# A change to a kernel

A Trainium2 kernel in Tile. Each change is traced through the code before it is run; then its result is given, and at the end why.

## The inputs

From the reference program:

~~~python
D_MODEL = 1024
BATCH = 1
SEQ = 256
DEPTH = 2
GRID_W = 64
CTX_LEN = 256
MLA_HEADS = 8
QK_NOPE = 64
QK_ROPE = 32
V_HEAD = 64
Q_LORA = 384
KV_LORA = 256
ROPE_BASE = 10000.0
Q_BLOCK = 128
MLA_SCALE = (QK_NOPE + QK_ROPE) ** -0.5
MLSTM_HEADS = 4
MQK = 64
MV = 128
CHUNK = 64
FGATE_BIAS_LO = 3.0
FGATE_BIAS_HI = 6.0
N_GROUPS = 4
EXPERTS_PER_GROUP = 8
N_EXPERTS = N_GROUPS * EXPERTS_PER_GROUP
TOP_K_IN_GROUP = 2
D_EXPERT = 256
DEEPNORM_ALPHA = (2 * DEPTH) ** 0.25
DEEPNORM_BETA = (8 * DEPTH) ** -0.25
LN_EPS = 1e-6
IN_SIZES = (Q_LORA, KV_LORA + QK_ROPE, MLSTM_HEADS * MQK, MLSTM_HEADS * MQK,
            MLSTM_HEADS * MV, MLSTM_HEADS * MV, 4 * MLSTM_HEADS, 2 * D_MODEL)
D_IN = sum(IN_SIZES)
F32 = jnp.float32
kernel_name = 'hybrid_mla_mlstm_hmoe_dit'
_drawn_inputs = setup_inputs
def setup_inputs(seed: int = 0) -> dict:
    key = jax.random.key(seed)
    ks = iter(jax.random.split(key, 40))
    L, D = DEPTH, D_MODEL
    def nrm(shape, scale):
        return jax.random.normal(next(ks), shape, F32) * scale
    def gain(shape):
        return 1.0 + nrm(shape, 0.05)
    fg = jnp.linspace(FGATE_BIAS_LO, FGATE_BIAS_HI, MLSTM_HEADS, dtype=F32)
    b_gates = jnp.concatenate([nrm((L, MLSTM_HEADS), 0.1), fg + nrm((L, MLSTM_HEADS), 0.1),
                               nrm((L, MLSTM_HEADS), 0.1), fg + nrm((L, MLSTM_HEADS), 0.1)], axis=-1)
    return {
        'x': nrm((BATCH, SEQ, D), 1.0),
        'c': nrm((BATCH, D), 1.0),
        'ctx': nrm((BATCH, CTX_LEN, D), 1.0),
        'c_ctx': nrm((D,), 1.0),
        'w_ada': nrm((L, D, 6 * D), D ** -0.5),
        'b_ada': nrm((L, 6 * D), 0.1),
        'w_in': nrm((L, D, D_IN), D ** -0.5),
        'b_gates': b_gates,
        'w_uq': nrm((L, Q_LORA, MLA_HEADS * (QK_NOPE + QK_ROPE)), Q_LORA ** -0.5),
        'w_uk': nrm((L, KV_LORA, MLA_HEADS * QK_NOPE), KV_LORA ** -0.5),
        'w_uv': nrm((L, KV_LORA, MLA_HEADS * V_HEAD), KV_LORA ** -0.5),
        'g_qn': gain((L, Q_LORA)),
        'g_kvn': gain((L, KV_LORA)),
        'g_mh': gain((L, MLSTM_HEADS * MV)),
        'w_bo_mla': nrm((L, MLA_HEADS * V_HEAD, D), (MLA_HEADS * V_HEAD) ** -0.5 * DEEPNORM_BETA),
        'w_bo_mlstm': nrm((L, MLSTM_HEADS * MV, D), (MLSTM_HEADS * MV) ** -0.5 * DEEPNORM_BETA),
        'w_out': nrm((L, D, D), D ** -0.5 * DEEPNORM_BETA),
        'ln1_g': gain((L, D)),
        'ln1_b': nrm((L, D), 0.02),
        'w_rg': nrm((L, D, N_GROUPS), D ** -0.5),
        'b_rg': nrm((L, N_GROUPS), 0.01),
        'w_re': nrm((L, D, N_EXPERTS), D ** -0.5),
        'b_re': nrm((L, N_EXPERTS), 0.01),
        'w_e_gate': nrm((L, N_EXPERTS, D, D_EXPERT), D ** -0.5),
        'w_e_up': nrm((L, N_EXPERTS, D, D_EXPERT), D ** -0.5),
        'w_e_down': nrm((L, N_EXPERTS, D_EXPERT, D), D_EXPERT ** -0.5 * DEEPNORM_BETA),
        'ln2_g': gain((L, D)),
        'ln2_b': nrm((L, D), 0.02),
    }
def setup_inputs(seed=0):
    import zlib
    import numpy as np
    out = dict(_drawn_inputs(seed))
    spreads = {}
    factors = {'w_uq': 2.898,
     'w_uk': 3.654,
     'g_qn': 8.0,
     'g_kvn': 8.0,
     'g_mh': 7.329,
     'b_rg': 4.593,
     'b_re': 3.996}
    for name, (base, spread) in spreads.items():
        noise = np.random.default_rng([zlib.crc32(name.encode()), seed]).standard_normal(out[name].shape)
        drawn = base * np.exp(spread * noise) if base else spread * noise
        out[name] = __import__('jax').numpy.asarray(drawn.astype(out[name].dtype))
    for name, factor in factors.items():
        out[name] = (out[name] * factor).astype(out[name].dtype)
    return out
~~~

## The kernel

This version passes the check below. Parts that the changes do not touch are left out, as marked.

~~~python
import math
from contextlib import ExitStack
import numpy as np
import concourse.bass as bass
import concourse.tile as tile
from concourse import mybir
F32 = mybir.dt.float32
F32R = mybir.dt.float32r
BF16 = mybir.dt.bfloat16
I32 = mybir.dt.int32
AF = mybir.ActivationFunctionType
OP = mybir.AluOpType
AX = mybir.AxisListType
D = 1024
NCTX = 256
T = 512
NT = 4
L = 2
DIN = 4272
E = 32
EPS = 1e-6
ALPHA = (2 * L) ** 0.25
# ... lines 23 to 25 left out
NSTAT = 2048
# ... lines 27 to 62 left out
INS = ["x", "c", "ctx", "c_ctx", "w_ada", "b_ada", "w_in", "b_gates", "w_uq", "w_uk", "w_uv", "g_qn", "g_kvn",
# ... lines 64 to 71 left out
class Kern:
    NW = 4
    NU = 40
    NST = 12
    NPM = 4
    UW = 516
    def __init__(self, tc, I, out, dbg=None, stop=None):
        self.tc, self.nc, self.I, self.out = tc, tc.nc, I, out
# ... lines 80 to 86 left out
    def u(self, dt=F32, name="u"):
        return self.mp.tile([128, self.UW], dt, tag="u", name=name, bufs=self.NU)[:, 0:512]
    def st(self, dt=F32, name="st"):
        return self.cp.tile([128, 512], dt, tag="st", name=name, bufs=self.NST)
    def pm(self, dt=F32, name="pm"):
        return self.cp.tile([128, 512], dt, tag="pm", name=name, bufs=self.NPM)
    def sm(self, shape, name, dt=F32, bufs=3):
        return self.cur.tile(shape, dt, tag="sm_" + name, name=name, bufs=bufs)
    def ps(self, kind="g", dt=F32):
        return self.pp.tile([128, 512], dt, tag="ps_" + kind, name="ps_" + kind, bufs=self.PSB[kind])
    def w(self, name="w"):
        if self.half is None:
            t = self.wp.tile([128, 2048], F32, tag="W", name=name, bufs=self.NW)
# ... lines 100 to 110 left out
        return self.wp.tile([128, 2048], F32, tag="W", name=name, bufs=self.NW)
    def w2(self, name="w2"):
        return self.ep.tile([128, 2048], F32, tag="W2", name=name, bufs=self.NW2)
    def rsqrt(self, out, v, name):
        self.newton(out, v, self.sm(list(v.shape), name + "_ra"))
    def newton(self, out, v, a):
        nc = self.nc
        nc.vector.tensor_scalar(out.bitcast(I32), v.bitcast(I32), -0.5, GUESS, op0=OP.mult, op1=OP.add)
        for _ in range(3):
            if v.shape[1] == 1:
                nc.vector.tensor_scalar(a, out, v, out, op0=OP.mult, op1=OP.mult)
            else:
                nc.vector.tensor_tensor(out=a, in0=out, in1=out, op=OP.mult)
                nc.vector.tensor_tensor(out=a, in0=a, in1=v, op=OP.mult)
            nc.vector.scalar_tensor_tensor(out, a, -1.5, out, op0=OP.add, op1=OP.mult)
    def sub(self, out, a, b):
# ... lines 127 to 133 stand in the diff
        pn = src.shape[0]
        hi, lo = self.pair(n, name, weights)
        def view(t):
            v = t[0:pn]
            if len(src.shape) == 3:
# ... lines 139 to 145 stand in the diff
        if n <= 256:
            a = new(F32R, name)
            return a[:, 0:n], a[:, 256:256 + n]
        return [new(F32R, name + c)[:, 0:n] for c in "hl"]
    def split_ps(self, src, hi, lo):
        self.nc.scalar.activation(hi, src, AF.Copy)
        self.nc.vector.tensor_tensor(out=lo, in0=src, in1=hi.bitcast(F32), op=OP.subtract)
    def mm3(self, out, terms):
        n = len(terms)
        for i, (ah, al, bh, bl) in enumerate(terms):
            self.nc.tensor.matmul(out, lhsT=ah, rhs=bh, start=(i == 0), stop=False)
            self.nc.tensor.matmul(out, lhsT=ah, rhs=bl, start=False, stop=False)
            self.nc.tensor.matmul(out, lhsT=al, rhs=bh, start=False, stop=(i == n - 1))
    def ln_stats(self, xs, eps=EPS):
        nc = self.nc
        n = len(xs)
        mv, r, v, a = (self.ss_tile([128, 4 if nm == "mv" else 2], nm) for nm in ("mv", "r", "v", "a"))
        mv = mv.rearrange("p (t c) -> p t c", c=2)
        for i, x in enumerate(xs):
            st = self.ss_tile([128, 2, 6], "st")
            for h in range(2):
                nc.vector.bn_stats(st[:, h], x[:, h * 512:(h + 1) * 512])
            nc.vector.bn_aggr(mv[:, i], st)
        for i in range(n):
            c = slice(i, i + 1)
            nc.vector.tensor_scalar(v[:, c], mv[:, i, 1:2], eps, 0.5, op0=OP.add, op1=OP.mult)
            self.newton(r[:, c], v[:, c], a[:, c])
        return [(mv[:, i, 0:1], r[:, i:i + 1]) for i in range(n)]
    def ln_scale(self, x):
        (mean, r), = self.ln_stats([x])
        nb = self.ss_tile([128, 1], "nb")
        self.nc.vector.scalar_tensor_tensor(nb, mean, -1.0, r, op0=OP.mult, op1=OP.mult)
        return r, nb
    def ss_tile(self, shape, name):
        return self.cp.tile(shape, F32, tag="ln_" + name, name="ln_" + name, bufs=5)
    def affine(self, dst, src, mean, r, g, b, fast):
        nc = self.nc
        if not fast:
            nb = self.ss_tile([128, 1], "nb")
            nc.vector.scalar_tensor_tensor(nb, mean, -1.0, r, op0=OP.mult, op1=OP.mult)
        for h in range(2):
            d, x = dst[h], src[h]
            if fast:
                nc.vector.scalar_tensor_tensor(d, x, mean, g[h], op0=OP.subtract, op1=OP.mult)
                nc.vector.scalar_tensor_tensor(d, d, r, b[h], op0=OP.mult, op1=OP.add)
            else:
                nc.scalar.activation(d, x, AF.Identity, scale=r, bias=nb)
                nc.gpsimd.tensor_tensor(out=d, in0=d, in1=g[h], op=OP.mult)
                nc.vector.tensor_tensor(out=d, in0=d, in1=b[h], op=OP.add)
    def router_weights(self, l):
        nc, I = self.nc, self.I
        self.wr = wr = self.cp.tile([128, 8, 36], F32, tag="wr", name="wr", bufs=1)
        self.br = self.cp.tile([128, 36], F32, tag="br", name="br", bufs=1)
        for o, w, nm in ((0, 4, "rg"), (4, 32, "re")):
            for t, src in ((wr[:, :, o:o + w], I["w_" + nm][l].rearrange("(k p) n -> p k n", p=128)),
                           (self.br[:, o:o + w], I["b_" + nm][l].partition_broadcast(128))):
                self.tc.keep_in_program_order(nc.sync.dma_start(out=t, in_=src))
        self.lgt = self.cp.tile([128, NT, 36], F32, tag="lgt", name="lgt", bufs=1)
    def logits(self, ts, out):
        nc = self.nc
        for t in ts:
            hT = []
            for g in range(2):
                p = self.ps("ta"[t % 2])
# ... lines 210 to 212 left out
                nc.scalar.activation(hT[g], p, AF.Copy)
# ... lines 214 to 216 left out
    def rows_of(self, src, name, new):
        res = []
        for h in range(2):
            t = new(name=name)
            self.nc.sync.dma_start(out=t, in_=src[h * 512:(h + 1) * 512].partition_broadcast(128))
# ... lines 222 to 227 left out
    def run(self):
        tc, nc, I = self.tc, self.nc, self.I
        with ExitStack() as ctx:
            self.cp = ctx.enter_context(tc.tile_pool(name="const", bufs=1))
            self.wp = ctx.enter_context(tc.tile_pool(name="wslots", bufs=self.NW))
            self.dp = ctx.enter_context(tc.tile_pool(name="dram", bufs=1, space=bass.MemoryType.DRAM))
            self.cur = self.cp
            self.setup()
            for l in range(L):
                self.l = l
                self.PSB = {"g": 2, "a": 3, "t": 2, "d": 1}
                self.half, self.wi = None, -1
                self.NU = 34 if l == L - 1 else 40
                with tc.tile_pool(name=f"mix{l}", bufs=1, reuse_waits="tile") as self.mp, \
                        tc.tile_pool(name=f"psx{l}", bufs=1, space=bass.MemoryType.PSUM, reuse_waits="tile") as self.pp:
                    self.cur = self.mp
                    self.mixer(l)
                if self.stop == f"mix{l}":
                    return
                self.PSB = {"g": 1, "a": 2, "t": 2, "d": 3}
                self.NW2 = 9 if l == L - 1 else 7
                self.spare = [self.X01] if l == L - 1 else []
                with tc.tile_pool(name=f"moe{l}", bufs=1, reuse_waits="tile") as self.ep, \
                        tc.tile_pool(name=f"psm{l}", bufs=1, space=bass.MemoryType.PSUM, reuse_waits="tile") as self.pp:
                    self.cur = self.ep
                    self.moe(l)
                if self.stop == f"moe{l}":
                    return
    def setup(self):
        nc, I = self.nc, self.I
        cst = self.cst = self.cp.tile([128, N_CST - C_CAPF], F32, name="cst")
        self.X01 = self.cp.tile([128, 2 * D], F32, name="X01")
        self.X = [self.X01[:, t * D:(t + 1) * D] if t < 2 else self.cp.tile([128, D], F32, name=f"X{t}") for t in range(NT)]
        self.cr = self.cp.tile([128, 2, 8], F32, name="cr")
        nc.sync.dma_start(out=self.cr[:, 0], in_=I["c_ctx"].rearrange("(p k) -> p k", k=8))
        nc.sync.dma_start(out=self.cr[:, 1], in_=I["c"].rearrange("o (p k) -> p (o k)", k=8))
        for t in range(NT):
            src = I["ctx"] if t < 2 else I["x"]
            nc.scalar.dma_start(out=self.X[t], in_=src[0, (t % 2) * 128:(t % 2) * 128 + 128, :])
            if t == 0:
                self.ident = self.cp.tile([128, 128], F32, name="ident")
                nc.scalar.dma_start(out=self.ident, in_=I["cst"][:, C_ID:C_ID + 128])
        self.capf = cst[:, C_CAPF - C_CAPF:C_CAPF - C_CAPF + 128]
        self.capb = cst[:, C_CAPB - C_CAPF:C_CAPB - C_CAPF + 128]
        self.misc = cst[:, C_MISC - C_CAPF:C_MISC - C_CAPF + N_MISC]
        self.identr = self.cp.tile([64, 64], F32R, name="identr")
        nc.scalar.activation(self.identr, self.ident[0:64, 0:64], AF.Copy)
        self.sT = self.cp.tile([128, 8, 32], F32, name="sT")
        nc.gpsimd.memset(self.sT, 0.0)
        th = self.sm([128, 2, 8], "th")
        nc.scalar.activation(th, self.cr, AF.Tanh, scale=0.5)
        nc.vector.scalar_tensor_tensor(th, th, 1.0, self.cr, op0=OP.add, op1=OP.mult)
# ... lines 280 to 285 stand in the diff
        self.onesb = self.cp.tile([128, 128], BF16, name="onesb")
        nc.vector.memset(self.onesb, 1.0)
        self.zr = self.zeros[0:64].to_broadcast([64, 512])
        self.small = []
        for l in range(L):
            bg, gq, gk = (self.cp.tile([128, w], F32, name=f"{nm}{l}") for nm, w in (("bg", 16), ("gq", 3), ("gk", 2)))
            self.bcast(bg, I["b_gates"][l])
            nc.gpsimd.dma_start(out=gq, in_=I["g_qn"][l].rearrange("(k p) -> p k", p=128))
            nc.gpsimd.dma_start(out=gk, in_=I["g_kvn"][l].rearrange("(k p) -> p k", p=128))
            self.small.append((bg, gq, gk))
        self.ss = [self.cp.tile([128, 2, 2, 8], F32, name=f"ss{l}") for l in range(L)]
    def ada(self, l, g, late=False):
        nc, I = self.nc, self.I
        wv = I["w_ada"][l].rearrange("(p k) n -> k p n", k=8)
        ps = self.ps("d")
        def bias():
# ... lines 302 to 308 stand in the diff
        for kb in range(8):
            if late:
                t = self.wm("wada")
                wt = self.halves2(t)
            else:
                wt = [self.w("wada") for c in range(2)]
            for c in range(2):
                d = nc.sync.dma_start(out=wt[c], in_=wv[kb][:, g * 2048 + c * 1024:g * 2048 + c * 1024 + 1024])
                if late:
                    self.tc.keep_in_program_order(d)
            for c in range(4):
                nc.tensor.matmul(ps[32 * c:32 * c + 32], lhsT=self.sT[:, kb],
                                 rhs=wt[c // 2][:, (c % 2) * 512:(c % 2) * 512 + 512],
                                 start=(kb == 0), stop=(kb == 7))
            if kb < 7:
                yield
        bt = bias() if bt is None else bt
        nc.vector.tensor_tensor(out=bt, in0=ps, in1=bt, op=OP.add)
        if g == 0:
            self.ada_cols(l, bt)
        for r in range(2):
            dst = self.ada_d[l][r:r + 1, g * 2048:g * 2048 + 2048].rearrange("o (c n) -> (o c) n", c=4)
            (nc.gpsimd if l else nc.sync).dma_start(out=dst, in_=bt[r:128:32])
        yield
    def ada_cols(self, l, o):
        nc = self.nc
        p = self.ps("t")
# ... lines 336 to 342 left out
    def ada_row(self, l, r, w):
        return self.ada_d[l][r, w * D:(w + 1) * D]
    def bcast(self, dst, row):
        self.nc.gpsimd.dma_start(out=dst, in_=row.partition_broadcast(128))
# ... lines 347 to 351 left out
    def chain(*gs):
        for g in gs:
            yield from g
    @staticmethod
    def weave(main, steps, fills):
        done = [0.0] * len(fills)
        for i in range(steps):
            next(main, None)
            for j, (g, n) in enumerate(fills):
                want = n * (i + 1) / steps
                while done[j] < want:
                    done[j] += 1
                    next(g, None)
    def load_cols(self, src, c0, n, extra=None):
        nk = src.shape[0] // 128
        tot = n + (extra[1] if extra else 0)
        kt = 1024 // tot
        kt = 4 if kt >= 4 else kt
        sv = src.rearrange("(k p) n -> p k n", p=128)
        res = []
        for k in range(0, nk, kt):
            v = self.w("wc")[:, 0:kt * tot].rearrange("p (k n) -> p k n", k=kt)
            for o, c, m in [(0, c0, n)] + ([(n, *extra)] if extra else []):
# ... lines 375 to 381 stand in the diff
                v = v[:, :, cols]
            nk, n = v.shape[1:]
# ... lines 384 to 390 stand in the diff
        tc, nc, I = self.tc, self.nc, self.I
        last = l == L - 1
        QT = [2, 3] if last else [0, 1, 2, 3]
        nq = len(QT) * 128
        q0 = QT[0] * 128
        mp = self.mp
        win = I["w_in"][l]
# ... lines 398 to 403 stand in the diff
            next(ada0)
# ... lines 405 to 411 stand in the diff
            for g in range(2):
                xn = (self.u if l else self.st)(name="xn")
                nc.scalar.activation(xn, self.X[t][:, g * 512:g * 512 + 512], AF.Identity, scale=r, bias=nb)
                p = self.ps("t")
                for k in range(4):
                    nc.tensor.transpose(p[:, k * 128:(k + 1) * 128], xn[:, k * 128:(k + 1) * 128], self.ident)
                if l == 0:
                    xT[t, g] = self.u(name="xT")
                    nc.scalar.activation(xT[t, g], p, AF.Copy)
                    continue
                oh, ol = hh[:, 4 * g:4 * g + 4, ts], hl[:, 4 * g:4 * g + 4, ts]
                pv = p.rearrange("p (k c) -> p k c", k=4)
                h = self.pm(name="h").rearrange("p (k c) -> p k c", k=4)
                ss = self.ss[l]
                for k in range(4):
                    k8 = 4 * g + k
                    sc, sh = ss[:, t // 2, 1, k8:k8 + 1], ss[:, t // 2, 0, k8:k8 + 1]
                    if k < 2:
                        nc.scalar.activation(h[:, k], pv[:, k], AF.Identity, scale=sc, bias=sh)
                    else:
# ... lines 432 to 440 stand in the diff
            wkr = self.wsplit(vkr)
            ss = self.ss[l]
            for k in range(8):
                h = self.pm(name="h")
                c = slice(k % 4 * 128, k % 4 * 128 + 128)
                for t in range(NT):
                    s = slice(t * 128, t * 128 + 128)
                    sc, sh = ss[:, t // 2, 1, k:k + 1], ss[:, t // 2, 0, k:k + 1]
                    if t == 3:
                        nc.gpsimd.tensor_scalar(h[:, s], xT[t, k // 4][:, c], sc, sh, op0=OP.mult, op1=OP.add)
                    elif t == 1:
                        nc.scalar.activation(h[:, s], xT[t, k // 4][:, c], AF.Identity, scale=sc, bias=sh)
                    else:
                        nc.vector.tensor_scalar(h[:, s], xT[t, k // 4][:, c], sc, sh, op0=OP.mult, op1=OP.add)
# ... lines 455 to 480 stand in the diff
        GN = 2 * l
        for dst, c0, t0, n, sc in ((mk, 928, 0, T, 1.0), (mq, 672, q0, nq, 0.125)):
            v = self.load_cols(win, c0, 256)
            for b in range(2):
                p = cm(v, b, t0, n)
                a = self.u(name="mqk")
                nc.scalar.activation(a[:, 0:n], p[:, 0:n], AF.Copy, scale=sc)
# ... lines 488 to 504 stand in the diff
                v = self.load_cols(win, 1696 + c * 256, 256)
                for t, p in tm(v, QT):
                    for i in range(2):
                        nc.scalar.activation(tpo[2 * c + i][:, t], p[:, i * 128:i * 128 + 128], AF.Tanh, scale=0.5)
                    yield
        qd = {}
        def kd_cols():
            for t in QT:
                qd[t] = self.u(name="qd")
            v = self.load_cols(win, 256, 256)
            for t, p in tm(v, range(NT)):
                if t in QT:
                    nc.scalar.activation(qd[t][:, 256:384], p[:, 0:128], AF.Copy)
                nc.vector.tensor_copy(kd[t][:, 0:128], p[:, 128:256])
                yield
        def qd_cols():
            v = self.load_cols(win, 0, 256)
            for t, p in tm(v, QT):
                nc.scalar.activation(qd[t][:, 0:256], p[:, 0:256], AF.Copy)
                yield
        def gate_cols(i, tg):
            for b2 in range(4):
                va = self.load_cols(win, (2224, 3248)[i] + b2 * 256, 256)
                for b in range(2):
                    p = cm(va, b, q0, nq)
                    if not last:
# ... lines 531 to 534 left out
                    nc.scalar.activation(tg[2 * b2 + b], p[:, 0:nq], AF.Tanh, scale=0.5)
                    yield
        def gated(i, src, stash, ahead=None):
            tgs = {} if ahead is None else ahead
            cols = gate_cols(i, tgs) if ahead is None else None
            for b2 in range(4):
                vo = self.load_cols(I[("w_bo_mla", "w_bo_mlstm")[i]][l], b2 * 256, 256)
                for b in range(2):
                    if cols:
                        next(cols)
                        yield
                    tg = tgs[2 * b2 + b]
                    ws = self.wsplit(vo, slice(b * 128, b * 128 + 128))
                    p = self.ps("g")
                    self.mm3(p[:, 0:nq], [(ws[k][0], ws[k][1], src[k][0][:, 0:nq], src[k][1][:, 0:nq])
                                          for k in range(4)])
                    nc.vector.scalar_tensor_tensor(tg, tg, 1.0, p[:, 0:nq], op0=OP.add, op1=OP.mult)
                    stash(2 * b2 + b, tg)
                    yield
        yB, yh, yl = {}, {}, {}
        def fin(m, tg):
            nc.gpsimd.tensor_tensor(out=tg, in0=tg, in1=yB[m], op=OP.add)
            yh[m], yl[m] = self.split_sb(tg, "y")
            if l == 0:
# ... lines 559 to 565 stand in the diff
        A = self.mla_setup(l, QT, qd, kd, krg[:, :, 0:32])
        tgB = {} if last else None
        parts = {"p": po_cols, "k": kd_cols, "K": A["kvn"], "v": A["kv"], "q": qd_cols, "Q": A["qnn"], "n": A["qn"],
# ... lines 569 to 577 stand in the diff
        fill = gated(1, hmT, lambda m, tg: yB.__setitem__(m, tg), tgB)
        ada10 = self.ada(1, 0) if l == 0 else iter(())
        att = A["attend"](oT)
        next(att)
        run(mlstm)
        self.weave(att, 7, [(fill, 10 if last else 14), (ada10, NA)])
        run(att)
        run(fill)
# ... lines 586 to 588 left out
        def load_rows():
            rows["g"] = self.rows_of(I["ln1_g"][l], "lg", self.u)
            rows["b"] = self.rows_of(I["ln1_b"][l], "lb", self.u)
# ... lines 592 to 594 left out
        def out_cols():
            for c in range(4):
                v, = self.load_cols(I["w_out"][l][c * 256:(c + 1) * 256], 0, 512)
                wo[0].extend(self.split_sb(v[:, k], "wo") for k in range(2))
                yield
        fill = out_cols()
        for i, _ in enumerate(gated(0, oT, fin)):
            if i == LR:
                load_rows()
            if i % 2 and i > 8:
                next(fill, None)
        run(fill)
# ... lines 607 to 611 left out
        self.tab = {r: [self.rows_of(self.ada_row(l, r, w), "tab", self.st) for w in (4, 3)] for r in kinds}
        wh = mp.tile([128, 8, 512], F32R, tag="hT", name="woh", bufs=2)
        wl = mp.tile([128, 8, 512], F32R, tag="hT", name="wol", bufs=2)
        for c, v in enumerate(self.load_cols(I["w_out"][l], 512, 512)):
            for k in range(2):
                k8 = 2 * c + k
                nc.scalar.activation(wh[:, k8], v[:, k], AF.Copy)
                self.sub(wl[:, k8], v[:, k], wh[:, k8].bitcast(F32))
# ... lines 620 to 622 left out
        def project(t, h):
            hs = slice(h * 512, h * 512 + 512)
            s = slice((t - QT[0]) * 128, (t - QT[0]) * 128 + 128)
            X = self.X[t][:, hs]
            p = self.ps("g")
            self.mm3(p, [(yh[k][:, s], yl[k][:, s], wo[h][k][0], wo[h][k][1]) for k in range(8)])
            a = self.pm(name="yo")
            nc.vector.scalar_tensor_tensor(a, p, 0.5 / ALPHA, g1[t // 2][h], op0=OP.mult, op1=OP.mult)
            eng = nc.vector if t == QT[-1] and h else nc.gpsimd
            return eng.tensor_tensor(out=X, in0=X, in1=a, op=OP.add)
        def norms(ts):
            for t, (mean, r) in zip(ts, self.ln_stats([self.X[t] for t in ts], EPS / ALPHA ** 2)):
                X2 = self.halves(self.X[t])
                self.affine(X2, X2, mean, r, lg, lb, str(t) in F1)
            for t, (mean, r) in zip(ts, self.ln_stats([self.X[t] for t in ts])):
                tab = self.tab[t // 2]
                self.h2[t] = [self.st(name="h2") for _ in range(2)]
                self.affine(self.h2[t], self.halves(self.X[t]), mean, r, tab[0], tab[1], str(t) in F2)
# ... lines 641 to 643 left out
        for t in QT:
            for h in range(2):
                done = project(t, h)
                if t == 2 and not last and h == 0:
# ... lines 648 to 654 left out
        pl = self.ps("a")
        for i in range(0, len(QT), 2):
            self.logits(QT[i:i + 2], pl)
        nq_ = slice(QT[0], NT)
        nc.vector.tensor_tensor(out=self.lgt[:, nq_], in0=pl[:, 0:NT * 36].rearrange("p (t c) -> p t c", t=NT)[:, nq_],
                                in1=self.br[:, None, :].to_broadcast([128, len(QT), 36]), op=OP.add)
        if not last:
            run(ada10)
        for t in QT:
            self.dump(f"x1_{l}_{t}", self.X[t])
    def gates(self, l, pg):
        nc, I = self.nc, self.I
        sm = self.sm
        bg = self.small[l][0]
        gb = sm([128, NT, 16], "gb", bufs=1)
        nc.vector.tensor_tensor(out=gb, in0=pg, in1=bg[:, None, :].to_broadcast([128, NT, 16]), op=OP.add)
# ... lines 671 to 676 left out
        nc.scalar.activation(ab, ab, AF.Exp, scale=-1.0)
        nc.vector.tensor_scalar(z, ab, 2.0, None, op0=OP.add)
        nc.vector.reciprocal(z, z)
# ... lines 680 to 688 left out
        gv = ga.rearrange("p (t x d c) -> p t x d c", t=NT, x=2, d=2)
# ... lines 690 to 692 left out
        yield
        p = self.ps("t")
        for t in range(NT):
# ... lines 696 to 698 left out
        def unrev(dst, src, p0, s0, fn):
            for lo, hi in ((0, 256), (256, 512)):
                rv = slice(hi - 1, lo - 1 if lo else None, -1)
                fn(dst[p0:p0 + 32, lo:hi], src[s0:s0 + 32, rv])
# ... lines 703 to 731 left out
    def mlstm(self, l, QT, gates, mq, mk, V1, tpo, out):
        nc, I = self.nc, self.I
# ... lines 734 to 741 left out
        def weights(h):
            b, ro = h // 2, 64 * (h % 2)
            nb = []
# ... lines 745 to 752 left out
            for s in range(NT):
# ... lines 754 to 764 left out
                for d in range(2):
# ... lines 766 to 768 left out
                    def cols(a, e, o):
# ... lines 770 to 778 left out
                    for a, e in runs([t for t in reach if t != s]):
                        nc.scalar.activation(wt[:, cols(a, e, off)], nb[d][:, (a - q0) * 128:(e - q0) * 128], AF.Exp,
                                             bias=ucol)
# ... lines 782 to 791 left out
        def values(h):
            hm = self.u(name="hm").rearrange("p (t c) -> p t c", t=4)
            for t in QT:
# ... lines 795 to 808 left out
                st = self.sm([128, 6], "hst", bufs=4)
# ... lines 810 to 812 left out
        def finish(h, hm):
# ... lines 814 to 827 left out
            hi, lo = self.pair(nq, "hmT")
# ... lines 829 to 841 left out
    def mla_setup(self, l, QT, qd, kd, kr):
        nc, I = self.nc, self.I
# ... lines 844 to 846 left out
        sm = self.sm
        _, gq, gk = self.small[l]
        S = {}
# ... lines 850 to 872 left out
        def kv_part():
            vk, = self.load_cols(I["w_uk"][l], 0, 512)
            vv, = self.load_cols(I["w_uv"][l], 0, 512)
# ... lines 876 to 886 left out
            k2 = self.pm(name="k2")[:, 0:256].rearrange("p (t c) -> p t c", t=NT)
# ... lines 888 to 923 left out
        def query(h):
# ... lines 925 to 930 left out
            src = S["uq"][:, :, (h % 2) * 96:(h % 2) * 96 + 96]
# ... lines 932 to 943 left out
        def soft(h):
            for grp in ([0, 1], [2], [3]):
# ... lines 946 to 960 left out
                for i in range(ng):
                    nc.scalar.activation(P[:, i * nk:i * nk + nk], sv[:, i], AF.Exp, scale=SCALE,
                                         bias=mx[:, i:i + 1], accum_out=su[:, i:i + 1])
# ... lines 964 to 987 left out
        def mix(hp, res):
# ... lines 989 to 995 left out
            hi, lo = self.pair(nq, "o")
# ... lines 997 to 1015 left out
    def route(self, l, QT):
        nc, I, sm, misc = self.nc, self.I, self.sm, self.misc
# ... lines 1018 to 1100 left out
        nc, sm, misc, V = self.nc, self.sm, self.misc, self.nc.vector
# ... lines 1102 to 1121 left out
    def moe(self, l):
        tc, nc, I, sm, ep = self.tc, self.nc, self.I, self.sm, self.ep
        last = l == L - 1
        QT = [2, 3] if last else [0, 1, 2, 3]
# ... lines 1126 to 1136 left out
        def load(es):
            res = {}
            for c in range(2):
                for e in es:
                    wt = self.wm("we")
                    r0 = (l * E + e) * 128
# ... lines 1143 to 1148 left out
        def load_down(es, by_cols):
            res = {}
            wt = {e: self.wm("we") for e in es}
            for c in range(2):
                for e in es:
                    w = wt[e][:, c * 1024:c * 1024 + 1024]
                    r0 = (l * E + e) * 128
                    if by_cols:
                        src = we[2][r0:r0 + 128].rearrange("p (k n) -> p k n", k=2)[:, :, c * 512:c * 512 + 512]
                        nc.sync.dma_start(out=w.rearrange("p (k n) -> p k n", k=2), in_=src)
                    else:
                        nc.sync.dma_start(out=w, in_=we[2][r0:r0 + 128, c * 1024:(c + 1) * 1024])
# ... lines 1161 to 1164 left out
        def load_indexed(ob, new=None):
# ... lines 1166 to 1170 left out
            if new is None:
                for k in range(8):
                    wt = self.st(name="wx")
# ... lines 1174 to 1176 left out
                for c in range(2):
                    for h in range(2):
                        Wd[0, c, h] = self.st(name="wx")
# ... lines 1180 to 1198 left out
        xrs = [ep.tile([128, D], F32, tag=f"xr{i}", name="xr", bufs=1) for i in range(3)]
        for x in xrs:
            nc.gpsimd.memset(x, 0.0)
        xi = [0]
        def gather(tok, m, x=None):
            ti = sm([128, 1], "ti", I32)
            if x is None:
                x = xrs[xi[0] % 3]
                xi[0] += 1
# ... lines 1208 to 1212 left out
        def turn(x, m):
            xs = ep.tile([128, 8, 128], F32, tag="xs", name="xs", bufs=2)
            xv = x.rearrange("s (p k) -> s k p", k=8)
            for h in range(2):
                p = self.ps("t")
# ... lines 1218 to 1220 left out
                nc.scalar.activation(xs[:, 4 * h:4 * h + 4, 0:m], pv, AF.Copy)
# ... lines 1222 to 1228 left out
        def who(s0, sfx=""):
            o = []
            for nm, by in (("tk", lambda c: iot[:, 0:N]), ("ws", lambda c: rows[:, 2 + c, 0:N])):
                v = sm([128, 3], nm + sfx, bufs=1 if sfx else 4)
                for c in range(2):
                    b_ = self.pm(name="pb")
                    nc.vector.scalar_tensor_tensor(b_[:, 0:N], rows[:, c, 0:N], float(s0), by(c),
                                                   op0=OP.is_equal, op1=OP.mult, accum_out=v[:, c:c + 1])
# ... lines 1237 to 1239 left out
        def up(xs, W, ne, ws):
            m = 64 * ne
            p = self.ps("g")
# ... lines 1243 to 1248 left out
            nc.vector.scalar_tensor_tensor(si[0:m], si[0:m], ws[0:m], p[0:m, 256:512], op0=OP.mult, op1=OP.mult)
            return si
        def hidden(si, ne):
            m = 64 * ne
            t = self.ps("t")
# ... lines 1254 to 1256 left out
            nc.scalar.activation(hT_[:, :, 0:m], t[:, 0:256].rearrange("p (c s) -> p c s", c=2)[:, :, 0:m], AF.Copy)
            return hT_
        def down(hT_, W, ne):
            m = 64 * ne
            yh, yl = ([self.st(F32R, nm) for h in range(2)] for nm in ("yh", "yl"))
            for h in range(2):
                p = self.ps("a")
# ... lines 1264 to 1270 left out
        def combine(parts, sums=None):
            for i, t in enumerate(QT):
                for h in range(2):
                    hs = slice(h * 512, h * 512 + 512)
                    p = self.ps("d")
# ... lines 1276 to 1279 left out
                    a = self.pm(name="acc") if sums else ep.tile([128, 512], F32, tag="acc", name="acc", bufs=2)
                    nc.vector.tensor_tensor(out=a, in0=p, in1=g2[t // 2][h], op=OP.mult)
                    X = self.X[t][:, hs]
                    if sums:
                        nc.vector.scalar_tensor_tensor(X, a, 1.0, X, op0=OP.mult, op1=OP.add,
                                                       accum_out=sums[t][:, h:h + 1])
                    else:
                        nc.gpsimd.tensor_tensor(out=X, in0=X, in1=a, op=OP.add)
# ... lines 1288 to 1298 stand in the diff
            tok, ws = who(NSTAT + 64 * ob, "" if new else "x")
            xs = turn(gather(tok, 64, None if new else xrs[2]), 64)
            yh, yl = down(hidden(up(xs, W, 1, ws), 1), Wd, 1)
            self.drain(combine([(place(NSTAT + 64 * ob), yh, yl, 64)]))
        done = []
        hid = None
        comb = iter(())
        def finish(hid):
# ... lines 1307 to 1311 left out
        def fetch(j):
            tok, ws = who(128 * j)
            return ws, gather(tok, 128)
# ... lines 1315 to 1317 left out
        o0, om = (0, 8) if last else (1, 16)
# ... lines 1319 to 1325 left out
        with tc.manual_schedule(engines={eng.PE}):
            xs = turn(got[0][1], 128)
            for j in range(E // 2):
                W = load([2 * j, 2 * j + 1])
                ws, _ = got.pop(j)
                si = up(xs, W, 2, ws)
# ... lines 1332 to 1337 left out
                if len(done) == 2 or last and done and j == E // 2 - 1:
                    self.drain(comb)
                    comb = combine(done)
                    done = []
                for _ in range(n):
                    next(comb, None)
                hid = hidden(si, 2), j
                if j == 3:
                    self.drain(comb)
# ... lines 1347 to 1352 stand in the diff
        lg, lb = ln2[:, 0:D], ln2[:, D:2 * D]
        self.drain(comb)
        sums = {t: sm([128, 3], "sum", bufs=n) for t in QT}
        comb = combine(done, sums)
        for t in QT:
            for h in range(2):
                next(comb)
            X = self.X[t]
            nm, s2 = self.ss_tile([128, 4], "mv")[:, 0:1], sums[t][:, 2:3]
            nc.vector.tensor_scalar(nm, sums[t][:, 0:1], sums[t][:, 1:2], -1.0 / D, op0=OP.add, op1=OP.mult)
            r = stats(X, nm, EPS / ALPHA ** 2)
            nc.vector.scalar_tensor_tensor(X, X, nm, lg, op0=OP.add, op1=OP.mult)
            if last:
                for h in range(2):
                    hs = slice(h * 512, h * 512 + 512)
                    nc.vector.scalar_tensor_tensor(X[:, hs], X[:, hs], r, lb[:, hs], op0=OP.mult, op1=OP.add)
                    nc.sync.dma_start(out=self.out[0, (t - 2) * 128:(t - 1) * 128, hs], in_=X[:, hs])
                continue
            nc.vector.scalar_tensor_tensor(X, X, r, lb, op0=OP.mult, op1=OP.add, accum_out=s2)
            self.dump(f"x2_{l}_{t}", X)
            nm, nb = self.ss_tile([128, 4], "mv")[:, 0:1], self.ss_tile([128, 1], "nb")
            nc.vector.tensor_scalar(nm, s2, -1.0 / D, None, op0=OP.mult)
            r = stats(X, nm, EPS)
            nc.vector.tensor_tensor(out=nb, in0=nm, in1=r, op=OP.mult)
            self.nlx[t] = (r, nb)
        if not last:
            self.drain(self.ada(1, 1, True))
            self.half = None
def kernel(**inputs):
# ... lines 1382 to 1384 left out
    arrays, I = {}, {}
    allin = {n: np.ascontiguousarray(inputs[n]) for n in INS}
    allin["cst"] = const_table()
    for n, a in allin.items():
        arrays[f"in_{n}"] = a
        I[n] = nc.dram_tensor(f"in_{n}", a.shape, mybir.dt.from_np(a.dtype), kind="ExternalInput").ap()
    out = nc.dram_tensor("out_0", (1, 256, D), F32, kind="ExternalOutput").ap()
    with tile.TileContext(nc, schedule_with_timeline_sim=True) as tc:
        Kern(tc, I, out).run()
    r = _run(nc, [arrays], core_ids=[0])
    return r.results[0]["out_0"]
~~~

## The check

Each version is built for the chip and then run in the instruction-level simulator with its race detector on. The run must end, and the outputs must be finite and agree with the reference within bounds. A version can fail by a data race, a semaphore race, a deadlock, NaN or inf, wrong values, a read of memory that it has not written, or a refusal by the build. The simulator fills memory that was never written with NaN and refuses most reads of bytes that still belong to an earlier tile. Tile gives a tile its slot at its first write; tiles of one tag take their slots in the order in which the code first writes them, while other ready work may be reordered; a deadlock over slots is found when the kernel is built.

## Change 1, to the kernel above

~~~diff
--- before.py
+++ after.py
@@ -127,7 +127,7 @@
         self.rr += 1
         eng = self.nc.gpsimd if self.rr % 3 == 0 else self.nc.vector
         eng.tensor_tensor(out=out, in0=a, in1=b, op=OP.subtract)
-    def split_sb(self, src, name="s", weights=False):
+    def split_sb(self, src, name="s", weights=False, pool=False):
         n = 1
         for s in src.shape[1:]:
             n *= s
@@ -139,7 +139,10 @@
                 v = v.rearrange("p (a b) -> p a b", a=src.shape[1])
             return v
         self.nc.scalar.activation(view(hi), src, AF.Copy)
-        self.sub(view(lo), src, view(hi).bitcast(F32))
+        if pool:
+            self.nc.gpsimd.tensor_tensor(out=view(lo), in0=src, in1=view(hi).bitcast(F32), op=OP.subtract)
+        else:
+            self.sub(view(lo), src, view(hi).bitcast(F32))
         return view(hi), view(lo)
     def pair(self, n, name, weights=False):
         new = self.st if weights else self.u
@@ -280,6 +283,10 @@
         nc.vector.tensor_scalar(self.sT[:, :, 0:2].rearrange("p k r -> p r k"), th, 0.5, None, op0=OP.mult)
         self.h2_d = [self.dp.tile([(NT - 2 * l) * 128, D], F32, name=f"h2d{l}") for l in range(L)]
         self.ada_d = [self.dp.tile([2, 6 * D], F32, name=f"ada{l}") for l in range(L)]
+        self.eps = {}
+        for e in (EPS, EPS / ALPHA ** 2):
+            self.eps[e] = self.cp.tile([128, 1], F32, name="eps")
+            nc.gpsimd.memset(self.eps[e], e)
         self.zeros = self.cp.tile([128, 1], F32, name="zeros")
         nc.gpsimd.memset(self.zeros, 0.0)
         self.trib = self.cp.tile([128, 128], BF16, name="trib")
@@ -302,7 +309,8 @@
             bt = self.pm(name="bada") if late else (self.u(name="bada") if first else self.w("bada")[:, 0:512])
             for c in range(4):
                 a = g * 2048 + c * 512
-                nc.sync.dma_start(out=bt[32 * c:32 * c + 32], in_=I["b_ada"][l, a:a + 512].partition_broadcast(32))
+                (nc.gpsimd if late else nc.sync).dma_start(out=bt[32 * c:32 * c + 32],
+                                                           in_=I["b_ada"][l, a:a + 512].partition_broadcast(32))
             return bt
         first = l == 0 and g == 0
         bt = bias() if first else None
@@ -375,7 +383,7 @@
                 self.nc.sync.dma_start(out=v[:, :, o:o + m], in_=sv[:, k:k + kt, c:c + m])
             res.append(v)
         return res
-    def wsplit(self, vs, cols=None):
+    def wsplit(self, vs, cols=None, far=False):
         res = []
         for v in vs:
             if cols is not None:
@@ -384,7 +392,7 @@
             step = 512 // n
             for k in range(0, nk, step):
                 m = min(step, nk - k)
-                h, lo = self.split_sb(v[:, k:k + m], "ws", True)
+                h, lo = self.split_sb(v[:, k:k + m], "ws", not far, far)
                 res += [(h[:, i], lo[:, i]) for i in range(m)]
         return res
     def mixer(self, l):
@@ -398,6 +406,29 @@
         run = self.drain
         hh = mp.tile([128, 8, 512], F32R, tag="hT", name="hTh", bufs=2)
         hl = mp.tile([128, 8, 512], F32R, tag="hT", name="hTl", bufs=2)
+        def tm(v, toks, ws=None):
+            ws = ws or self.wsplit(v)
+            n = v[0].shape[2]
+            for t in toks:
+                p = self.ps("g")
+                s = slice(t * 128, t * 128 + 128)
+                self.mm3(p[:, 0:n], [(hh[:, k, s], hl[:, k, s], ws[k][0], ws[k][1]) for k in range(8)])
+                yield t, p
+        def start_tiles():
+            k2 = [self.u(name="kd") for i in range(2)]
+            V1.extend(mp.tile([128, self.UW], F32, tag="u", name="v1", bufs=self.NU).rearrange("p (a b) -> p a b", a=NT)
+                      for h in range(4))
+            for h in range(4):
+                nc.gpsimd.memset(V1[h][:, :, 128:129], 1.0)
+            return (self.sm([128, NT, 48], "krg", bufs=1),
+                    {t: k2[t // 2][:, (t % 2) * 256:(t % 2) * 256 + 256] for t in range(NT)}, k2)
+        def kr_out(t, p):
+            nc.scalar.activation(kd[t][:, 128:256], p[:, 0:128], AF.Copy)
+            nc.vector.tensor_copy(krg[:, t], p[:, 128:176])
+        def mv_out(c, t, p):
+            for i in range(2):
+                nc.scalar.activation(V1[2 * c + i][:, t, 0:128], p[:, i * 128:i * 128 + 128], AF.Copy)
+        V1 = []
         xT = {}
         if l == 0:
             ada0 = self.ada(0, 0)
@@ -405,7 +436,9 @@
         else:
             vkr = self.load_cols(win, 512, 160, (2208, 96))
             wkr = self.wsplit(vkr)
-            ada0 = self.ada(1, 2)
+            krg, kd, kd2 = start_tiles()
+            vv = [self.load_cols(win, 1184 + c * 256, 256) for c in range(2)]
+            wmv = []
         for t in range(NT):
             r, nb = self.nlx[t] if l else self.ln_scale(self.X[t])
             ts = slice(t * 128, t * 128 + 128)
@@ -432,9 +465,14 @@
                         nc.vector.tensor_scalar(h[:, k], pv[:, k], sc, sh, op0=OP.mult, op1=OP.add)
                 nc.scalar.activation(oh, h, AF.Copy)
                 self.sub(ol, h, oh.bitcast(F32))
-                next(ada0)
-        run(ada0)
+            if l:
+                if t == 0:
+                    wmv = [self.wsplit(v, None, True) for v in vv]
+                kr_out(t, next(tm(vkr, [t], wkr))[1])
+                for c in range(2):
+                    mv_out(c, t, next(tm(vv[c], [t], wmv[c]))[1])
         if l == 0:
+            run(ada0)
             tc.keep_in_program_order(nc.sync.dma_start(out=self.cst, in_=I["cst"][:, C_CAPF:]))
             nc.vector.tensor_copy(self.trib, self.cst[:, C_TRI - C_CAPF:C_TRI - C_CAPF + 128])
             vkr = self.load_cols(win, 512, 160, (2208, 96))
@@ -455,26 +493,16 @@
                 nc.scalar.activation(hh[:, k], h, AF.Copy)
                 self.sub(hl[:, k], h, hh[:, k].bitcast(F32))
                 self.dump(f"h{k}", h)
-        def tm(v, toks, ws=None):
-            ws = ws or self.wsplit(v)
-            n = v[0].shape[2]
-            for t in toks:
-                p = self.ps("g")
-                s = slice(t * 128, t * 128 + 128)
-                self.mm3(p[:, 0:n], [(hh[:, k, s], hl[:, k, s], ws[k][0], ws[k][1]) for k in range(8)])
-                yield t, p
         def cm(v, b, toks0, n):
             ws = self.wsplit(v, slice(b * 128, b * 128 + 128))
             p = self.ps("g")
             s = slice(toks0, toks0 + n)
             self.mm3(p[:, 0:n], [(ws[k][0], ws[k][1], hh[:, k, s], hl[:, k, s]) for k in range(8)])
             return p
-        krg = self.sm([128, NT, 48], "krg", bufs=1)
-        kd2 = [self.u(name="kd") for i in range(2)]
-        kd = {t: kd2[t // 2][:, (t % 2) * 256:(t % 2) * 256 + 256] for t in range(NT)}
-        for t, p in tm(vkr, range(NT), wkr):
-            nc.scalar.activation(kd[t][:, 128:256], p[:, 0:128], AF.Copy)
-            nc.vector.tensor_copy(krg[:, t], p[:, 128:176])
+        if l == 0:
+            krg, kd, kd2 = start_tiles()
+            for t, p in tm(vkr, range(NT), wkr):
+                kr_out(t, p)
         gen = self.gates(l, krg[:, :, 32:48])
         next(gen)
         mq, mk = [], []
@@ -488,17 +516,12 @@
                 dst.append(a)
                 if (dst is mk, b) == ((True, 1), (False, 0), (False, 1))[GN]:
                     next(gen)
-        V1 = [mp.tile([128, self.UW], F32, tag="u", name="v1", bufs=self.NU).rearrange("p (a b) -> p a b", a=NT)
-              for h in range(4)]
         tpo = [self.u(name="tpo").rearrange("p (a b) -> p a b", a=4) for h in range(4)]
-        for h in range(4):
-            nc.gpsimd.memset(V1[h][:, :, 128:129], 1.0)
         def mv_cols():
-            for c in range(2):
+            for c in range(0 if l else 2):
                 v = self.load_cols(win, 1184 + c * 256, 256)
                 for t, p in tm(v, range(NT)):
-                    for i in range(2):
-                        nc.scalar.activation(V1[2 * c + i][:, t, 0:128], p[:, i * 128:i * 128 + 128], AF.Copy)
+                    mv_out(c, t, p)
                     yield
         def po_cols():
             for c in range(2):
@@ -559,7 +582,7 @@
                 self.dump(f"y{m}", tg)
         fill = mv_cols()
         for _ in range(4):
-            next(fill)
+            next(fill, None)
         gates = next(gen)
         run(fill)
         hmT = [None] * 4
@@ -569,9 +592,9 @@
                  "g": lambda: gate_cols(1, tgB)}
         fill = [parts[x]() for x in ("kKqQpvng" if last else "kKqQpvn")]
         fill = self.chain(*fill)
-        fill2 = self.chain(*[self.ada(0, g) for g in (1, 2)]) if l == 0 else iter(())
+        fill2 = self.chain(*[self.ada(0, g) for g in (1, 2)]) if l == 0 else self.ada(1, 2)
         mlstm = self.mlstm(l, QT, gates, mq, mk, V1, tpo, hmT)
-        self.weave(mlstm, 10, [(fill, 32 if last else 34), (fill2, 16)])
+        self.weave(mlstm, 10, [(fill, 32 if last else 34), (fill2, 8 if last else 16)])
         run(fill)
         run(fill2)
         oT = [None] * 4
@@ -1288,11 +1311,14 @@
                     yield
         def stats(X, nm, eps):
             v, a, r = (self.ss_tile([128, 2], x) for x in "var")
-            q, v, a, r = v[:, 1:2], v[:, 0:1], a[:, 0:1], r[:, 0:1]
-            xi[0] += 1
-            nc.scalar.activation(xrs[xi[0] % 3], X, AF.Square, bias=nm, accum_out=q)
-            nc.vector.tensor_scalar(v, q, 0.5 / D, 0.5 * eps, op0=OP.mult, op1=OP.add)
-            self.newton(r, v, a)
+            q, v, a, r0, r = v[:, 1:2], v[:, 0:1], a[:, 0:1], r[:, 0:1], r[:, 1:2]
+            junk = self.cp.tile([128, 1024], BF16, tag="st", name="junk", bufs=self.NST)
+            nc.scalar.activation(junk, X, AF.Square, bias=nm, accum_out=q)
+            nc.scalar.activation(r0, q, AF.Sqrt, scale=1.0 / D, bias=self.eps[eps])
+            nc.vector.tensor_scalar(v, q, -0.5 / D, -0.5 * eps, op0=OP.mult, op1=OP.add)
+            nc.vector.reciprocal(r0, r0)
+            nc.vector.tensor_scalar(a, r0, v, r0, op0=OP.mult, op1=OP.mult)
+            nc.vector.scalar_tensor_tensor(r, a, 1.5, r0, op0=OP.add, op1=OP.mult)
             return r
         def extra(ob, new=None):
             W, Wd = load_indexed(ob, new)
@@ -1347,6 +1373,8 @@
                     if not last:
                         extra(0, self.wm)
         finish(hid)
+        warm = self.ss_tile([128, 1], "nb")
+        nc.scalar.activation(warm, self.eps[EPS], AF.Sqrt)
         ln2 = self.wm("ln2")
         for i, nm in enumerate(("ln2_g", "ln2_b")):
             nc.sync.dma_start(out=ln2[:, i * D:i * D + D], in_=I[nm][l].partition_broadcast(128))
~~~

### Trace

1. The diff, in its order.
   - `split_sb` gains `pool`, which sends the low-part subtract to GpSimd.
   - `setup` gains `self.eps`, two [128,1] F32 tiles in the `const` pool, each memset on GpSimd.
   - `ada`: the late bias loads move to the gpsimd DMA queue.
   - `wsplit` gains `far`: pairs come from tag `u` instead of `st`, and the subtract goes to GpSimd.
   - `mixer`: `tm`, `start_tiles`, `kr_out` and `mv_out` are hoisted. Layer 1 projects the `kr` and `mv` columns inside the `t` loop, with `vv` loaded early.
   - `ada(1, 2)` moves from the `t` loop to `fill2`, and `mv_cols` is empty in layer 1.
   - `stats`: the bit-guess Newton becomes Sqrt, reciprocal and one Newton step, with a BF16 `junk` in tag `st`.
   - `moe` gains `warm`, a Sqrt into an `ln_nb` tile.

2. `split_sb` and `wsplit`. Both operands of the GpSimd subtract are SBUF: `src` is a weight slice in tag `W` and `hi` is a `u` tile. Of the memory spaces, the Trainium skill's GPSIMD page forbids PSUM, and neither operand is there, so their placement is legal. With `n = 256`, `step = 2` and `n * step = 512`, each split takes the two-tile branch of `pair`, so `hi` and `lo` are separate `u` tiles of 512 columns. Closed.

3. `self.eps`, keys first. `EPS = 1e-6`, and `ALPHA = 4 ** 0.25` makes the second key about 5e-7. `stats` is called with `EPS / ALPHA ** 2` and `EPS`, the same float expressions, so both lookups hit.

4. `self.eps`, slots. The lines are:
   `for e in (EPS, EPS / ALPHA ** 2):`
   `self.eps[e] = self.cp.tile([128, 1], F32, name="eps")`
   `nc.gpsimd.memset(self.eps[e], e)`
   Is there one slot or two? The pool is `tc.tile_pool(name="const", bufs=1)`, and the call passes neither `tag` nor `bufs`. Tiles without a tag take their name as the tag, and loop tiles of one name share the pool's slots. The surrounding code is written to that rule: `X{t}`, `h2d{l}`, `ada{l}`, `ss{l}` and `{nm}{l}` all put the index in the name, and every deliberately repeated name carries an explicit `tag` and `bufs`. Here both trips use "eps", so two tiles share one slot.

5. Following the two trips. Trip 1 memsets the EPS tile, which takes the only slot. Trip 2's memset is the first write of the second tile, so it needs the slot back. A slot is released after every accessor of its tile. The EPS tile's accessors are its memset, `warm` in each layer's `moe`, and in layer 0 the Sqrt of `stats(X, nm, EPS)` for each of four `t`.
   Could those readers finish before trip 2's memset? For `t = 0`, `stats(X, nm, EPS / ALPHA ** 2)` reads the second tile through `bias=self.eps[eps]`. Its `r` feeds the `scalar_tensor_tensor` that writes `X` with `accum_out=s2`; `s2` gives the next `nm`; only then does `stats(X, nm, EPS)` read the first tile. So the second memset waits for the release of the first tile, that release waits for a reader, and that reader waits for data computed from the second tile. The cycle holds on every order. In addition, layer 1's `warm` lies behind all of layer 0.
   In the code the second memset also stands ahead of `nc.gpsimd.memset(self.zeros, 0.0)`. Reordering other ready work does not free the slot.

6. `ada` late bias: plain DMAs of 512 columns into a `pm` tile, legal from GpSimd. The `tensor_tensor` that reads `bt` is a tracked dependence. Closed.

7. Layer 1 `mixer`. `krg`, `kd` and `V1` are bound by `start_tiles()` before the loop. At `t = 0`, `kr_out` writes `kd[0][:, 128:256]` and `krg[:, 0]` from PSUM columns 0:176 of a 256-column product (160 + 96). At `t = 3` the slice is `hh[:, k, 384:512]`, written in the same trip. Each `next(tm(...))` issues its whole `mm3` before its yield. `V1[h][:, :, 128:129]` is memset and columns 0:128 come from `mv_out`, so all 129 columns have a writer.
   Slots of `u`: 2 `kd`, 4 `V1`, and `wmv` with 2 columns × 4 splits × 2 = 16, giving 22 plus `xn`, against `NU = 34`. The `wkr` pairs take 8 of 12 `st` slots. No shortage is visible in the printed allocations.

8. `mv_cols` with `range(0)` yields nothing, and `next(fill, None)` absorbs that. `fill2` for layer 1 is `ada(1, 2)`, which has eight yields; 8 over 10 weave steps plus `run(fill2)` drains it before the later `ada_row` reads. Closed.

9. `stats`. `junk` is 1024 × 2 = 2048 bytes, the size of an `st` slot. Arithmetic: `r0 = 1/sqrt(q/D + eps)`, `v = -0.5(q/D + eps)`, `a = r0·v·r0 ≈ -0.5`, `r = (a + 1.5)·r0 ≈ r0`. The sign is right, and the step mends the loose Sqrt that the Trainium skill's ScalarE page warns of. `r0` and `r` use separate columns of one `[128, 2]` tile. Values close.

10. `warm` takes one `ln_nb` slot of 5 and has no later reader, so it releases before the four kept `nb` tiles need the rest. Its input is the EPS tile of step 5.

11. Weighing. Steps 2, 3 and 6 to 10 show no fault. Step 5 gives a slot cycle present on every schedule: two long-lived constants under one name in a one-slot pool. It is met at build time, before any value exists. The remaining doubt is whether the default tag really follows `name`, which the indexed names elsewhere support. The forecast is a deadlock over the `eps` slot.

Verdict before the run: it deadlocks (chance of passing: 5 in 100).

### Result

The version deadlocked.

~~~text
DeadlockException: Deadlock detected!
Tile eps_90 (needed by I-91, InstMemset from kernel.py::289) is waiting for a slot of tag 'eps' (without tag= or offset=, a tile's tag is its name) of pool 'const' (bufs=1); all of that tag's slots are held by eps_88.
Tile wc_10566 (needed by I-10567, InstDMACopy from kernel.py::383) is waiting for a slot of tag 'W' of pool 'wslots' (bufs=4); all of that tag's slots are held by ln2_9778, wc_10036, wc_10068, wc_10071.
If the tiles on a line above must be live at the same time, raise bufs= for their tag or give some of them another tag.
  line 1420, in kernel: with tile.TileContext(nc, schedule_with_timeline_sim=True) as tc:
~~~

## Trying a fix

Step 5 found this fault: eps_90, written by I-91 at line 289, waits for the one 'eps' slot of 'const' that eps_88 holds. The W line, wc_10566 behind ln2_9778 and three wc tiles, is likely its consequence. Each constant needs its own tag.

~~~diff
--- before.py
+++ after.py
@@ -286,5 +286,5 @@
         self.eps = {}
         for e in (EPS, EPS / ALPHA ** 2):
-            self.eps[e] = self.cp.tile([128, 1], F32, name="eps")
+            self.eps[e] = self.cp.tile([128, 1], F32, name=f"eps{len(self.eps)}")
             nc.gpsimd.memset(self.eps[e], e)
         self.zeros = self.cp.tile([128, 1], F32, name="zeros")
~~~

The dictionary has length 0 and then 1 when the names are formed, so tags eps0 and eps1 each own a slot and both memsets can run at once. The price is one more small constant tile in SBUF. The remaining risk is that the W line shows a second shortage, among ln2, the early vkr and vv loads and the next wc tile; ln2 should release once layer 0's stats can run, which makes that unlikely. Chance of passing: 85 in 100.

The patched version passed the check.

The run confirms that separate tags let the build finish and the check pass; the patched version was not run on a chip. The W line went with the same one-line patch, as the cause had called likely, so the slots of `wslots` suffice as they stand. The patch cures the fault. It gives up nothing of the change and adds no order; its price is one small constant tile. A tag for each constant is one of the two ways that the message names, so it was not strictly needed: `bufs=2` on that call would also give the two tiles a slot each.

## Why change 1 failed

The message states the deciding rule: without `tag=` or `offset=`, a tile's tag is its name, so one name in a `bufs=1` pool is one slot where the call passes no `bufs=`. Before the change `stats` took its epsilon as the immediate `0.5 * eps` and needed no constant tile. The neighbouring tiles made in loops, such as `X{t}` and `ss{l}`, carry an index in the name, which gives each its own slot.

On a chip. The build stops while the instructions are being ordered, so no program exists and nothing reaches a chip.

The trace in hindsight. Steps 4 and 5 decided it and hold: one name, one slot, and a first tile whose reader depends on the second. Step 11's doubt about the default tag is settled by the message, and its "before any value exists" agrees with the build-time stop. Step 7's slot count rests on printed allocations only, and it did not foresee the W line; the patched version passed with the W code untouched. The pass also bears out the forecasts of steps 9 and 10 for the check's inputs.

To carry over. When a change makes more tiles under one tag, given by `tag=` or by a fixed name, than the tag has slots, check whether any use of an earlier tile depends on work that needs the first write of the tile waiting for its slot.
